# A change to a kernel

A Trainium2 kernel in raw Bass. Each change is traced through the code before it is run; then its result is given, and at the end why.

## The inputs

From the reference program:

~~~python
D_MODEL = 1024
BATCH = 1
SEQ = 512
DEPTH = 1
MIX_WIDTH = D_MODEL
POOL_WIDTH = D_MODEL // 4
POOL_WINDOWS = (2, 4, 8, 16)
POOL_GROUP = POOL_WIDTH // len(POOL_WINDOWS)
HEAD_DIM = 64
ATTN_WIDTH = MIX_WIDTH - POOL_WIDTH
N_HEADS = ATTN_WIDTH // HEAD_DIM
DILATED_CONFIGS = ((128, 1), (512, 4), (2048, 16))
BLOCK = 128
ROPE_THETA = 10000.0
IN_WIDTH = POOL_WIDTH + 3 * ATTN_WIDTH
_FF_RAW = -(-8 * D_MODEL // 3)
D_FF = ((_FF_RAW + 255) // 256) * 256
EPS = 1e-6
DEPTH_2 = 2
CHUNK = 64
N_MIXERS = 2
RET_HEADS = 4
RET_QK_DIM = 256
RET_V_DIM = 512
RET_IN = 2 * RET_HEADS * RET_QK_DIM + 2 * RET_HEADS * RET_V_DIM
SB_HEADS = 16
SB_HEAD_DIM = D_MODEL // SB_HEADS
SB_QBLOCK = 128
FFN_HIDDEN = -(-(8 * D_MODEL) // (3 * 256)) * 256
N_RET = (DEPTH_2 + 1) // 2
N_SB = DEPTH_2 // 2
_drawn_inputs = setup_inputs
def setup_inputs(seed=0):
    out = dict(first_inputs(seed))
    for name, value in second_inputs(seed + 1).items():
        if name != "x":
            out[name + "_2"] = value
    return out
def setup_inputs(seed=0):
    import zlib
    import numpy as np
    out = dict(_drawn_inputs(seed))
    spreads = {}
    factors = {'mix_norm_2': 3.348,
     'ffn_norm_2': 4.622,
     'ret_out_norm_2': 7.667,
     'sb_q_norm_2': 99.496,
     'sb_k_norm_2': 99.315}
    for name, (base, spread) in spreads.items():
        noise = np.random.default_rng([zlib.crc32(name.encode()), seed]).standard_normal(out[name].shape)
        drawn = base * np.exp(spread * noise) if base else spread * noise
        out[name] = __import__('jax').numpy.asarray(drawn.astype(out[name].dtype))
    for name, factor in factors.items():
        out[name] = (out[name] * factor).astype(out[name].dtype)
    return out
~~~

## The kernel

This version passes the check below. Parts that the changes do not touch are left out, as marked.

~~~python
from contextlib import ExitStack
import numpy as np
import concourse.bass as bass
from concourse import mybir
P = 128
T = 512
D = 1024
DC = D // P
FF = 2816
FC = FF // P
HALF = FC // 2
POOL_TILES = 2
PAIRS1 = 6
RET_H, RET_QT, RET_VT = 4, 2, 4
# ... lines 15 to 35 left out
U_DOWN3 = U_FFN3 + 2 * FC
# ... lines 37 to 53 left out
class Unit:
    def __init__(self, first, i=0, step=0):
        assert step % 2 == 0
        self.s = first % 2
        self.m = i * (step // 2) + first // 2 if step else first // 2
        self.first = first
    def __add__(self, n):
        u = Unit(self.first + n)
        u.m = self.m + ((self.first + n) // 2 - self.first // 2)
        return u
    @property
    def index(self):
        return self.m * 2 + self.s
class Steps:
    def __init__(self, eng, sem):
        self.eng, self.sem, self.base, self.n, self.start = eng, sem, 0, 0, 0
    def at(self, index, per, but=0):
# ... lines 71 to 75 left out
    def done(self, ins):
        ins.then_inc(self.sem, 1)
        self.n += 1
    def wait(self, back=0):
        self.eng.wait_ge(self.sem, self.base + self.n - back)
def build(nc, ins, out_t):
    ctx = ExitStack()
    with ctx:
# ... lines 84 to 87 left out
        def sem(name):
            return ctx.enter_context(nc.semaphore(name))
# ... lines 90 to 92 left out
        X = sb("X", [P, DC, T])
        HH = sb("HH", [P, DC, T], F32R)
        HL = sb("HL", [P, DC, T], F32R)
        RAW = [sb(f"RAW{s}", [P, HALF, P]) for s in range(2)]
        WH = [sb(f"WH{s}", [P, HALF, P], F32R) for s in range(2)]
        WL = [sb(f"WL{s}", [P, HALF, P], F32R) for s in range(2)]
# ... lines 99 to 109 left out
        MH, ML, G1, SG, U1, HD, F = scratch([
# ... lines 111 to 124 left out
        def place(u, chunks=DC):
# ... lines 126 to 130 left out
        def back(u):
# ... lines 132 to 169 left out
        B = [ctx.enter_context(nc.psum_tensor(f"B{n}", [P, T], F32)) for n in range(8)]
        s_raw = [sem(f"raw_landed{s}") for s in range(2)]
        s_hi = sem("weights_hi")
        s_lo = sem("weights_lo")
        s_hi_used = sem("weights_hi_used")
        s_unit = sem("unit_done")
# ... lines 176 to 194 left out
        s_taken = sem("tile_taken")
# ... lines 196 to 207 left out
        s_out = sem("output_stored")
# ... lines 209 to 213 left out
        s_m = sem("mixed_ready")
# ... lines 215 to 218 left out
        def wait_unit(eng, u):
            eng.wait_ge(s_unit, u.index + 1)
        def split_hi(act, u, chunks):
# ... lines 222 to 225 left out
            if isinstance(u.m, int) and u.index in OWN:
                act.wait_ge(s_unit, OWN_FREE[u.index])
            elif not (isinstance(u.m, int) and u.index < 2):
                act.wait_ge(s_hi_used, u.index + 1 - back(u))
            if isinstance(u.m, int) and u.index == 4:
                act.wait_ge(s_lo, 3)
            act.copy(wh, raw).then_inc(s_hi, 1)
        def use_unit(pe, u, bank, chunks, xh, xl, k0=0, start=True, stop=True, before=None):
            if before is not None:
                start_unit(pe, u, bank, chunks, xh, xl, before, k0, start)
                finish_unit(pe, u, bank, chunks, xh, xl, before, k0, stop)
                return
            high_part(pe, u, bank, chunks, xh, xl, k0, start)
            low_part(pe, u, bank, chunks, xh, k0, stop)
        def high_part(pe, u, bank, chunks, xh, xl, k0=0, start=True, halfway=None, at=DC // 2):
            wh = WH[u.s]
            pe.wait_ge(s_hi, u.index + 1)
            for c in range(chunks):
                if halfway is not None and c == at:
                    halfway()
                pe.matmul(bank, wh[:, c, :], xh[:, k0 + c, :], start=(start and c == 0), stop=False)
                mm = pe.matmul(bank, wh[:, c, :], xl[:, k0 + c, :], start=False, stop=False)
            mm.then_inc(s_hi_used, 1)
        def low_part(pe, u, bank, chunks, xh, k0=0, stop=True):
            wl = WL[u.s]
            pe.wait_ge(s_lo, u.index + 1)
            for c in range(chunks):
                mm = pe.matmul(bank, wl[:, c, :], xh[:, k0 + c, :], start=False,
                               stop=(stop and c == chunks - 1))
            mm.then_inc(s_unit, 1)
        def start_unit(pe, u, bank, chunks, xh, xl, before, k0=0, start=True):
            wh, wl, lag = WH[u.s], WL[u.s], 2
            pe.wait_ge(s_hi, u.index + 1)
            for c in range(chunks - 1 + lag):
                if c < chunks - 1:
                    before(k0 + c)
                    pe.matmul(bank, wh[:, c, :], xh[:, k0 + c, :], start=(start and c == 0), stop=False)
                    pe.matmul(bank, wh[:, c, :], xl[:, k0 + c, :], start=False, stop=False)
                if c == lag:
                    pe.wait_ge(s_lo, u.index + 1)
                if c >= lag:
                    pe.matmul(bank, wl[:, c - lag, :], xh[:, k0 + c - lag, :], start=False, stop=False)
        def some_chunks(pe, u, bank, which, xh, xl, before, weights=None):
            wh, wl = weights or (WH[u.s], WL[u.s])
            if 0 in which:
                pe.wait_ge(s_hi, u.index + 1)
                pe.wait_ge(s_lo, u.index + 1)
            for c in which:
                before(c)
                pe.matmul(bank, wh[:, c, :], xh[:, c, :], start=(c == 0), stop=False)
                pe.matmul(bank, wh[:, c, :], xl[:, c, :], start=False, stop=False)
                pe.matmul(bank, wl[:, c, :], xh[:, c, :], start=False, stop=False)
        def finish_unit(pe, u, bank, chunks, xh, xl, before, k0=0, stop=True, weights=None):
            (wh, wl), c = weights or (WH[u.s], WL[u.s]), chunks - 1
            before(k0 + c)
            pe.matmul(bank, wh[:, c, :], xh[:, k0 + c, :], start=False, stop=False)
            pe.matmul(bank, wh[:, c, :], xl[:, k0 + c, :], start=False, stop=False).then_inc(s_hi_used, 1)
            pe.matmul(bank, wl[:, c, :], xh[:, k0 + c, :], start=False, stop=stop).then_inc(s_unit, 1)
# ... lines 284 to 289 stand in the diff
        a_sin = sem("a_qk_times_sine")
        a_qk = sem("a_qk_ready")
        a_vs = sem("a_v_scaled")
        a_vt = sem("a_v_turned")
        a_v = sem("a_v_ready")
        a_scores = sem("a_scores_ready")
        a_mask_start = sem("a_masking_started")
        a_masked = sem("a_scores_masked")
# ... lines 298 to 368 left out
        def _(sp):
            def load_unit(u, source, chunks):
                if isinstance(u.m, int) and (u.index in OWN or u.index in BACK):
                    sp.wait_ge(s_raw[u.s], u.m * 16)
                if not (isinstance(u.m, int) and (u.index < 2 or u.index in OWN)):
                    sp.wait_ge(s_lo, u.index + 1 - back(u))
                sp.dma_start(place(u, chunks)[0], source).then_inc(s_raw[u.s], 16)
            at = {False: 0, True: 0}
            first = 0
            for count, chunks, large in STRETCHES:
                stream = ins["w_large" if large else "w_small"].rearrange("u p (c n) -> u p c n", c=chunks)
                start = 0
                if first == 0:
                    sp.dma_start(GAINS[:], ins["gains"]).then_inc(s_gains, 16)
                    for c in (1, 2):
                        sp.dma_start(X[:, c, :], ins["x_t"][:, c, :]).then_inc(s_x_in[c], 16)
                    sp.dma_start(RAW[0][:, 4:DC, :], stream[0][:, 4:DC, :]).then_inc(s_raw[0], 16)
                    for c in (5, 7):
                        sp.dma_start(X[:, c, :], ins["x_t"][:, c, :]).then_inc(s_x_in[c], 16)
                    sp.dma_start(RAW[1][:, 0:4, :], stream[1][:, 0:4, :]).then_inc(s_raw[1], 16)
                    load_unit(Unit(2), stream[2], chunks)
                    sp.wait_ge(s_x_in[DC - 2], 16)
                    for dst, name in CONSTS:
                        sp.dma_start(dst, ins[name]).then_inc(s_const, 16)
                    sp.wait_ge(s_raw[0], Unit(2).m * 16 + 16)
                    sp.dma_start(RAW7[:], stream[4]).then_inc(s_raw[0], 16)
# ... lines 395 to 397 left out
                if first == 0:
                    with sp.Fori(start, (U_OUT1 + 6) // 2) as i:
# ... lines 400 to 404 left out
                if first == U_DOWN1:
                    with sp.Fori(0, DC - 1) as i:
# ... lines 407 to 415 left out
                if first == U_SB:
                    with sp.Fori(start, (U_LAST - U_SB) // 2) as i:
                        for n in range(2):
                            load_unit(Unit(first + n, i, 2), stream[i * 2 + (at[large] + n)], chunks)
                    sp.wait_ge(b_later, (2 * PAIRS3 - 2) * 3)
                    sp.wait_ge(s_raw[0], Unit(U_LAST - 2).m * 16 + 16)
                    sp.dma_start(RAW4[:], stream[at[large] + U_LAST - U_SB]).then_inc(s_raw[0], 16)
                    load_unit(Unit(U_LAST + 1), stream[at[large] + U_LAST + 1 - U_SB], chunks)
                    start = (U_LAST - U_SB) // 2 + 1
                if start < count // 2:
                    with sp.Fori(start, count // 2) as i:
                        for n in range(2):
# ... lines 428 to 437 stand in the diff
                raw, wh, wl = place(u, chunks)
                pool.wait_ge(s_hi, u.index + 1)
                if not (isinstance(u.m, int) and (u.index < 2 or u.index in OWN)):
                    pool.wait_ge(s_unit, u.index + 1 - back(u))
                pool.tensor_tensor(wl, raw, wh.bitcast(F32), ALU.subtract).then_inc(s_lo, 1)
            pool.memset(RB[:], 0.0).then_inc(s_warm, 1)
            pool.memset(UP[:], 0.0).then_inc(a_zero, 1)
            pool.memset(WA[:], 0.0).then_inc(a_zero, 1)
            pool.memset(WB[:], 0.0).then_inc(a_zero, 1)
            first = 0
            cuts = [(U_OUT1 + 6, DC), (U_FFN1 + 4 - U_OUT1 - 6, DC), (U_DOWN1 - U_FFN1 - 4, DC), (14, HALF), (2, HALF), (6, DC)]
            stretches = cuts + [(STRETCHES[2][0] - 6, DC), (U_SB - U_DOWN2, HALF), (2, DC), (U_LAST - U_SB - 2, DC),
                                (U_DOWN3 - U_LAST, DC), (U_END - U_DOWN3, HALF)]
            for count, chunks in stretches:
# ... lines 452 to 459 left out
                if first in (U_OUT1 + 6, U_DOWN1 + 14, U_RET):
                    for n in range(count):
                        if first + n < U_RET + 4 and first == U_RET:
                            continue
                        if first + n == U_RET + 4:
                            pool.wait_ge(s_sq_used, 8 * 4 + 8)
                            pool.wait_ge(s_lo, Unit(U_RET + 4).index)
# ... lines 467 to 474 left out
                if first == U_LAST:
# ... lines 476 to 478 left out
                    pool.tensor_tensor(WL4[:], RAW4[:], WH4[:].bitcast(F32), ALU.subtract).then_inc(s_lo, 1)
# ... lines 480 to 487 left out
        def _(pe):
# ... lines 489 to 497 left out
            def ready_h(which):
                return lambda k: pe.wait_ge(s_h, 8 * which + k + 1)
            def last_by_halves(n, t, units, chunks, xh, xl, banks, means):
                outs = [(B[b][:, 0:T // 2], half) for b, half in zip(banks, (FIRST, SECOND))]
                mean_first, mean_second = (B[b][:, 0:T // 2] for b in means)
                for u in units[:-1]:
                    _, wh, wl = place(u, chunks)
                    pe.wait_ge(s_hi, u.index + 1)
                    pe.wait_ge(s_lo, u.index + 1)
# ... lines 507 to 514 left out
                    mm.then_inc(s_unit, 1)
                k0, u = chunks * (len(units) - 1), units[-1]
                _, wh, wl = place(u, chunks)
                pe.wait_ge(s_hi, u.index + 1)
                pe.wait_ge(s_lo, u.index + 1)
                out, half = outs[0]
# ... lines 521 to 525 left out
                if not t:
# ... lines 527 to 530 left out
                    pe.matmul(mean_first, MEAN[:], SQ[1][:, FIRST], start=False, stop=True).then_inc(f_mean, 1)
                out, half = outs[1]
                for c in range(chunks):
                    if t and c == 5:
                        pe.wait_ge(f_added, 1)
                        pe.matmul(mean_first, MEAN[:], ACC[:, FIRST], start=True, stop=True).then_inc(f_mean, 1)
# ... lines 537 to 541 left out
                mm.then_inc(s_unit, 1)
            def second_mean(n, bank):
                if n == 3:
                    pe.wait_ge(s_sq_used, 8 * n + 8)
                    pe.matmul(B[bank][:, 0:T // 2], MEAN[:], ACC[:, SECOND], start=True, stop=True).then_inc(f_mean, 1)
                    return
                pe.wait_ge(s_squared, 8 * n + 8)
                pe.matmul(B[bank][:, 0:T // 2], MEAN[:], SQ[1][:, SECOND], start=False, stop=True).then_inc(s_sq_used, 1)
            def first_units_after_post(u0, which, n, mean):
                units = [(B[bank], *place(Unit(u0 + k))[1:]) for k, bank in enumerate((2, 3, 4))]
                pe.wait_ge(s_hi, Unit(u0 + 2).index + 1)
                pe.wait_ge(s_lo, Unit(u0 + 2).index + 1)
# ... lines 554 to 563 left out
                for c in range(BY_HALVES):
                    chunk(c, FIRST, lambda: pe.wait_ge(f_h_hi, c + 1), lambda: pe.wait_ge(f_h, c + 1), first=(c == 0))
                for c in range(DC - 2):
                    chunk(c, SECOND if c < BY_HALVES else slice(0, T), lambda: pe.wait_ge(s_h_hi, 8 * which + c + 1),
                          lambda: pe.wait_ge(s_h, 8 * which + c + 1))
                pe.wait_ge(s_h_hi, 8 * which + DC - 1)
                for bank, wh, _ in units:
                    pe.matmul(bank[:], wh[:, DC - 2, :], HH[:, DC - 2, :], start=False, stop=False)
                pe.wait_ge(s_h, 8 * which + DC - 1)
                for bank, wh, _ in units:
                    pe.matmul(bank[:], wh[:, DC - 2, :], HL[:, DC - 2, :], start=False, stop=False)
                pe.wait_ge(s_h, 8 * which + DC)
# ... lines 576 to 578 left out
                for bank, _, wl in units:
                    pe.matmul(bank[:], wl[:, DC - 2, :], HH[:, DC - 2, :], start=False, stop=False)
                    pe.matmul(bank[:], wl[:, DC - 1, :], HH[:, DC - 1, :], start=False, stop=True).then_inc(s_unit, 1)
            def ffn(f, u0, before, n=None):
                def pair(i, before=None):
                    if before is None:
                        pe.wait_ge(s_gate, i + FC * f)
                    use_unit(pe, Unit(u0, i, 2), B[0][:], DC, HH, HL, before=before)
                    if before is not None and n is not None:
                        mean_of_sum(n)
                    if before is None:
                        pe.wait_ge(s_up, i + FC * f)
                    use_unit(pe, Unit(u0 + 1, i, 2), B[1][:], DC, HH, HL)
                if before is None:
                    pe.wait_ge(s_taken, 8)
                    use_unit(pe, Unit(u0 + 3), B[5][:], DC, HH, HL)
                    high_part(pe, Unit(u0 + 4), B[0][:], DC, HH, HL, halfway=lambda: mean_of_sum(n), at=5)
                    low_part(pe, Unit(u0 + 4), B[0][:], DC, HH)
                    use_unit(pe, Unit(u0 + 5), B[1][:], DC, HH, HL)
                    pe.wait_ge(s_gate, 1)
                    use_unit(pe, Unit(u0 + 6), B[2][:], DC, HH, HL)
                    pe.wait_ge(s_up, 1)
                    use_unit(pe, Unit(u0 + 7), B[3][:], DC, HH, HL)
                else:
# ... lines 603 to 611 stand in the diff
                            use_unit(pe, Unit(u0 + per * b + q, i, 2 * per), B[b][:], chunks, xh, xl,
                                     k0=chunks * q, start=(q == 0), stop=(q == per - 1),
                                     before=before if b == 0 else None)
                if not started:
                    two(0, before)
# ... lines 617 to 624 stand in the diff
                        use_unit(pe, Unit(u0 + 6 * per + q), B[0][:], chunks, xh, xl, k0=chunks * q, start=(q == 0),
                                 stop=(q == per - 1))
                    pe.wait_ge(s_taken, 8 * o + 6)
                    last_by_halves(2 * o + 1, o, [Unit(u0 + 7 * per + q) for q in range(per)], chunks, xh, xl, *halves)
            def outputs_by_halves(o, u0, chunks, xh, xl, before):
                def two(i, before=None):
                    for q in range(2):
                        for b in range(2):
                            if before is None and q == 0:
                                pe.wait_ge(s_taken, i * 2 + (8 * o + b - 1))
                            use_unit(pe, Unit(u0 + 2 * q + b, i, 4), B[b][:], chunks, xh, xl,
                                     k0=chunks * q, start=(q == 0), stop=(q == 1),
                                     before=before if b == 0 else None)
                two(0, before)
                with pe.Fori(1, DC // 2) as i:
                    two(i)
            def ready_m1(k):
                pe.wait_ge(s_m, POOL_DONE[k] if k < POOL_TILES else PAIR_DONE[k - POOL_TILES])
            def some_out(b, which):
                if 0 in which:
# ... lines 645 to 648 left out
                some_chunks(pe, Unit(U_OUT1 + b), B[b][:], which, M1H, M1L, ready_m1)
            def finish_out(b):
                finish_unit(pe, Unit(U_OUT1 + b), B[b][:], DC, M1H, M1L, ready_m1)
            def pool_product(t):
                pe.wait_ge(p_d, t + 1)
                pe.wait_ge(s_m, PAIR_DONE[2 * t])
                pe.matmul(B[7][:], WPOOL[:, t, :], DF[:, t, :], start=True, stop=True).then_inc(p_y, 1)
            def attn_stage(j, a):
# ... lines 657 to 688 left out
                def values(a, ap):
# ... lines 690 to 694 left out
                    elif a:
                        pe.wait_ge(s_m, PAIR_DONE[a - 1])
# ... lines 697 to 749 left out
            def first_unit(u, bank):
                for c in range(DC + 2):
                    if c in (0, 4):
                        pe.wait_ge(*((s_first_hi, 1) if c == 0 else (s_hi, u.index + 1)))
                    if c in (2, 6):
                        pe.wait_ge(*((s_first_lo, 1) if c == 2 else (s_lo, u.index + 1)))
# ... lines 756 to 763 left out
                mm.then_inc(s_unit, 1)
# ... lines 765 to 777 left out
            outputs(1, U_DOWN1, 2, HALF, MH, ML, lambda k: pe.wait_ge(s_m, M_BASE[1] + k + 1), halves=((6, 5), (7, 4)))
# ... lines 779 to 786 left out
            def ret_head(h, first):
# ... lines 788 to 791 left out
                def project_v(n):
                    u = unit(n)
                    pe.wait_ge(s_hi, u.index + 1)
                    if first:
                        for k in range(2):
# ... lines 797 to 804 left out
                            if n == 2 or k == 1:
                                pe.wait_ge(s_lo, u.index + 1)
                                for kl in (k,) if n == 2 else range(2):
                                    cl = 2 * n + kl
                                    wl = WL[u.s][:, RET_VT * kl:RET_VT * (kl + 1), :]
# ... lines 810 to 812 left out
                        mm.then_inc(s_unit, 1)
                        return
                    pe.wait_ge(s_lo, u.index + 1)
                    for k in range(2):
                        c = 2 * n + k
                        wh, wl = (w[u.s][:, RET_VT * k:RET_VT * (k + 1), :] for w in (WH, WL))
                        for tb in range(TB):
                            xh, xl = (x[:, c, P * tb:P * tb + P] for x in (HH, HL))
# ... lines 821 to 825 left out
                    mm.then_inc(s_unit, 1)
                def first_v():
                    def chunk(c, blocks, ready_hi, ready, done=False):
# ... lines 829 to 831 left out
                        wh, wl = (w[u.s][:, RET_VT * (c % 2):RET_VT * (c % 2 + 1), :] for w in (WH, WL))
# ... lines 833 to 869 left out
                if first:
                    pe.wait_ge(s_taken, 8 * 2)
# ... lines 872 to 903 left out
            pe.wait_ge(s_taken, 8 * 2 - 1)
# ... lines 905 to 909 left out
            def ready_m2(k):
                if k == 4:
                    head_mean(RET_H - 1)
                pe.wait_ge(s_m, M_BASE[2] + k + 1)
            outputs_by_halves(2, U_RETO, DC, M2H, M2L, ready_m2)
            pe.wait_ge(s_taken, 8 * 3 - 1)
            ffn(1, U_FFN2, ready_h(3), n=5)
            pe.wait_ge(s_gate, 2 * FC)
            outputs(3, U_DOWN2, 2, HALF, MH, ML, lambda k: pe.wait_ge(s_m, M_BASE[3] + k + 1))
            def ready_m3(k):
                pe.wait_ge(s_m, M_BASE[4] + k + 1)
# ... lines 921 to 935 left out
            def third_lo(which):
                pe.wait_ge(s_lo, U_LAST + 1)
# ... lines 938 to 941 left out
            def stick_stage(j, jp, a, ap):
# ... lines 943 to 957 left out
                def later(h):
# ... lines 959 to 961 left out
                    def add(weights, bank, o, at, w, start=False, stop=False, parts=(SPH, SPL)):
# ... lines 963 to 971 left out
                    if j is not None:
                        pe.wait_ge(b_xlo, hd * 2 + 1)
                        add(ALL[:], b0, P, 0, 384, stop=True, parts=(XH, XL)).then_inc(b_later, 1)
                    else:
                        add(ALL[:], b0, P, T_AT[1], 384)
                        add(ALL[:], b0, 256, T_AT[2], 256)
                        add(ALL[:], b0, 384, T_AT[3], P, stop=True).then_inc(b_later, 1)
# ... lines 979 to 981 left out
                    if j is not None:
                        pe.wait_ge(b_xlo, hd * 2 + 2)
                        add(ALL[:], b1, P, 384, 256, stop=True, parts=(XH, XL)).then_inc(b_later, 1)
                    else:
                        add(ALL[:], b1, P, T_AT[2], 256)
                        add(ALL[:], b1, 256, T_AT[3], P, stop=True).then_inc(b_later, 1)
# ... lines 988 to 990 left out
                    add(ALL[:], b2, o2 + P, T_AT[3], P, stop=True).then_inc(b_later, 1)
                def values():
                    pe.wait_ge(b_w, a * 2 + 2)
                    pe.wait_ge(b_v, a + 1)
                    pe.wait_ge(s_m, a + M_BASE[4])
# ... lines 996 to 1009 left out
                def head_mean(n, bank):
# ... lines 1011 to 1013 left out
                    if a is not None:
                        pe.wait_ge(s_m, a + M_BASE[4])
# ... lines 1016 to 1036 left out
                else:
                    if first:
                        pe.wait_ge(s_taken, 8 * 4 - 1)
                        use_unit(pe, u, B[0][:], DC, HH, HL, before=ready_h(4))
                        mean_of_sum(6)
                    else:
                        pe.wait_ge(b_v, jj)
                        use_unit(pe, u, B[0][:], DC, HH, HL)
                        pe.wait_ge(b_rq, jj * 2)
                    use_unit(pe, u + 1, B[1][:], DC, HH, HL)
# ... lines 1047 to 1049 left out
                    if a is not None:
                        high_part(pe, u + 2, B[0][:], DC, HH, HL, halfway=lambda: head_mean(0, 7))
                        later(0)
                        head_mean(1, 1)
                    else:
                        high_part(pe, u + 2, B[0][:], DC, HH, HL, halfway=lambda: head_mean(1, 1), at=6)
# ... lines 1056 to 1064 left out
                        z(Z_ORDER[4:])
            stick_stage((0, 0), 0, None, None)
            stick_stage((1, 0), 1, 0, 0)
            with pe.Fori(0, PAIRS3 // 2 - 1) as i:
                stick_stage((i * 2 + 2, i + 1), 0, i * 2 + 1, 1)
                stick_stage((i * 2 + 3, i + 1), 1, i * 2 + 2, 0)
            stick_stage(None, None, PAIRS3 - 1, 1)
            outputs(4, U_OUT3, 1, DC, M3H, M3L, ready_m3, started=3)
# ... lines 1073 to 1079 stand in the diff
            def square(n, c, b, src):
                if not (n == 0 and isinstance(c, int) and c < 2):
                    act.wait_ge(s_sq_used, c + (8 * n - 1))
                act.activation(SQ[b][:], src, ACT.Square).then_inc(s_squared, 1)
            def input_hi(c, g):
                act.activation(HH[:, c, :], X[:, c, :], ACT.Copy, scale=gain(g, c)).then_inc(s_h_hi, 1)
            def sum_hi(n):
                act.wait_ge(s_sq_used, 8 * n + 8)
# ... lines 1088 to 1093 left out
            def ffn(f, u0, chunks_after, ahead=()):
                def pair(i, chunks, splits=None):
                    first, second = (Unit(u0 + 2, i, 2), Unit(u0 + 3, i, 2)) if splits is None else splits
# ... lines 1097 to 1103 left out
                    act.copy(MH[:, i, :], HD[:]).then_inc(s_m_hi, 1)
# ... lines 1105 to 1107 left out
                with act.Fori(len(ahead), FC - 1) as i:
                    pair(i, DC)
                pair(FC - 1, chunks_after)
            def outputs(o, n, u0, per, chunks, chunks_after, gain_next=None, begun=False):
                def two(i, after, begun=False, ahead=False):
                    for b in range(2):
                        c = i * 2 + b
                        splits = range(per)
                        if begun and per == 2 and b == 0:
                            splits = (1,)
                        elif begun and per == 1:
                            splits = (1,)
                        elif ahead:
                            splits = (1,) if b == 0 else ()
                        for q in splits:
                            split_hi(act, Unit(u0 + per * b + q + 2, i, 2 * per),
                                     after if per * b + q + 2 >= 2 * per else chunks)
                        if gain_next is not None:
                            act.wait_ge(s_taken, c + (8 * o + 1))
                            square(n, c, b, X[:, c, :])
                            input_hi(c, gain_next)
                act.preload_act_table_set(LOG_EXP)
                if begun:
                    two(0, chunks, begun=True)
                if begun and per == 1:
                    two(1, chunks, ahead=True)
                with act.Fori((2 if per == 1 else 1) if begun else 0, DC // 2 - 1) as i:
                    two(i, chunks)
                two(DC // 2 - 1, chunks_after)
            def outputs_post(o, n, u0, per, chunks, gain_post, ahead, behind):
                def take_square(c, b, u):
                    act.wait_ge(s_unit, u.index + 1)
                    square(n, c, b, B[b][:])
                def take(c, b):
                    act.activation(F[:, c, :], B[b][:], ACT.Copy, scale=gain(gain_post, c)).then_inc(s_taken, 1)
                def two(i):
                    for b in range(2):
                        for q in range(per):
                            split_hi(act, Unit(u0 + per * b + q + 2, i, 2 * per), chunks)
                        take_square(i * 2 + b, b, Unit(u0 + per * b + per - 1, i, 2 * per))
                        take(i * 2 + b, b)
# ... lines 1149 to 1158 left out
            def after_post(t, n, last, updated, banks, means, gain_post, g, split=None):
                b0, b1 = (B[b][:, 0:T // 2] for b in banks)
                m0, m1 = (B[b][:, 0:T // 2] for b in means)
                def hi_first(c):
                    act.wait_ge(f_x, t * BY_HALVES + c + 1)
                    act.activation(HH[:, c, FIRST], X[:, c, FIRST], ACT.Copy, scale=gain(g, c)).then_inc(f_h_hi, 1)
                act.wait_ge(f_out, t + 1)
                act.wait_ge(s_sq_used, 8 * n + 6)
                act.activation(SQ[1][:, FIRST], b0, ACT.Square).then_inc(f_squared, 1)
                act.wait_ge(f_mean, t + 1)
                act.activation(ACC[:, FIRST], m0, ACT.Ln, bias=EPSC).then_inc(f_root, 1)
                act.wait_ge(f_root, t + 1)
                act.activation(RB[:, FIRST], ACC[:, FIRST], ACT.Exp, scale=-0.5).then_inc(f_rb, 1)
                hi_first(0)
                act.wait_ge(s_unit, last + 1)
                act.activation(SQ[1][:, SECOND], b1, ACT.Square).then_inc(s_squared, 1)
# ... lines 1175 to 1180 left out
                act.activation(ACC[:, SECOND], m1, ACT.Ln, bias=EPSC).then_inc(s_root, 1)
                act.wait_ge(s_root, n + 1)
                act.activation(RB[:, SECOND], ACC[:, SECOND], ACT.Exp, scale=-0.5).then_inc(s_rb, 1)
                hi_first(3)
                act.activation(F[:, DC - 1, FIRST], b0, ACT.Copy, scale=gain(gain_post, DC - 1))
                act.activation(F[:, DC - 1, SECOND], b1, ACT.Copy, scale=gain(gain_post, DC - 1)).then_inc(s_taken, 1)
                for c in range(DC):
                    half = SECOND if c < BY_HALVES else slice(0, T)
                    act.wait_ge(s_x_new, updated + c + 1)
                    act.activation(HH[:, c, half], X[:, c, half], ACT.Copy, scale=gain(g, c)).then_inc(s_h_hi, 1)
                    if split is not None and c in (4, 6):
                        split_hi(act, split + (c - 4) // 2, DC)
                    act.activation(SQ4[:, c, :], X[:, c, :], ACT.Square).then_inc(s_squared, 1)
            small = ins["w_small"].rearrange("u p (c n) -> u p c n", c=DC)
            act.dma_start(X[:, 0, :], ins["x_t"][:, 0, :]).then_inc(s_x_in[0], 16)
            act.preload_act_table_set(LOG_EXP)
            act.dma_start(RAW[0][:, 0:4, :], small[0][:, 0:4, :]).then_inc(s_first, 16)
            for c in (3, 4, 6):
                act.dma_start(X[:, c, :], ins["x_t"][:, c, :]).then_inc(s_x_in[c], 16)
# ... lines 1200 to 1212 left out
            for c in range(DC):
                act.activation(SQ4[:, c, :], X[:, c, :], ACT.Square).then_inc(s_squared, 1)
# ... lines 1215 to 1219 left out
            def pool_scale(t):
                act.wait_ge(p_y, t + 1)
                if t:
                    act.wait_ge(s_m, POOL_DONE[t - 1])
# ... lines 1224 to 1315 left out
            def ret_head(h):
# ... lines 1317 to 1343 left out
                act.wait_ge(s_unit, unit(3).index + 1)
# ... lines 1345 to 1489 left out
            stick_stage((1, 0), 1, 0, 0)
            with act.Fori(0, PAIRS3 // 2 - 1) as i:
                stick_stage((i * 2 + 2, i + 1), 0, i * 2 + 1, 1)
                stick_stage((i * 2 + 3, i + 1), 1, i * 2 + 2, 0)
            last_hi()
            stick_stage(None, None, PAIRS3 - 1, 1)
            outputs(4, 7, U_OUT3, 1, DC, DC, gain_next=G_FFN3, begun=True)
            sum_hi(7)
# ... lines 1498 to 1503 stand in the diff
            def zero_sum(n):
                dve.memset(ACC[:], 0.0).then_inc(s_zeroed, 1)
            def add_square(n, c, b):
                dve.wait_ge(s_squared, c + (8 * n + 1))
                dve.wait_ge(s_zeroed, SUMS[n])
                if not (n == 0 and isinstance(c, int) and c == 0):
                    dve.wait_ge(s_sq_used, c + 8 * n)
                dve.tensor_tensor(ACC[:], ACC[:], SQ[b][:], ALU.add).then_inc(s_sq_used, 1)
            def input_lo(which, c, g):
                dve.wait_ge(s_h_hi, c + (8 * which + 1))
                dve.scalar_tensor_tensor(out=HL[:, c, :], in0=X[:, c, :], scalar=gain(g, c),
# ... lines 1515 to 1518 left out
            def ffn(f, u0, banks=()):
                def pair(i, gate, up):
                    wait_unit(dve, Unit(u0, i, 2))
                    dve.tensor_tensor(G1[:], gate, RB[:], ALU.mult).then_inc(s_gate, 1)
                    wait_unit(dve, Unit(u0 + 1, i, 2))
                    dve.tensor_tensor(U1[:], up, RB[:], ALU.mult).then_inc(s_up, 1)
                    dve.wait_ge(s_silu, i + (FC * f + 1))
                    dve.wait_ge(s_up, i + (FC * f + 1))
                    dve.tensor_tensor(HD[:], SG[:], U1[:], ALU.mult).then_inc(s_hidden, 1)
                    dve.wait_ge(s_m_hi, i + (M_BASE[[1, 3, 5][f]] + 1))
                    dve.wait_ge(s_hidden, i + (FC * f + 1))
                    dve.tensor_tensor(ML[:, i, :], HD[:], MH[:, i, :].bitcast(F32), ALU.subtract).then_inc(s_m, 1)
                for n, (gate, up) in enumerate(banks):
# ... lines 1532 to 1538 stand in the diff
                        if not post:
                            wait_unit(dve, Unit(u0 + (2 + b if by_halves else per * b + per - 1), i, 2 * per))
                            dve.tensor_tensor(X[:, c, :], X[:, c, :], B[banks[b]][:], ALU.add).then_inc(s_taken, 1)
                        if n is not None:
                            add_square(n, c, b)
                        if g is not None:
                            dve.wait_ge(s_taken, c + (8 * o + 1))
                            input_lo(which, c, g)
                if n is not None:
                    zero_sum(n)
                def update(c, bank):
                    wait_unit(dve, Unit(u0 + c))
                    dve.tensor_tensor(X[:, c, :], X[:, c, :], B[bank][:], ALU.add).then_inc(s_taken, 1)
                def rest(c):
                    add_square(n, c, c % 2)
                    input_lo(which, c, g)
                if third is not None:
                    for c, bank in enumerate((0, 1, third[0])):
                        update(c, bank)
                    rest(0)
                    rest(1)
# ... lines 1560 to 1567 stand in the diff
                dve.wait_ge(s_sum_hi, MEANS[n] - 1)
                dve.tensor_tensor(ACCL[:], ACC[:], ACCH[:].bitcast(F32), ALU.subtract).then_inc(s_sum_lo, 1)
            def add_squares(n):
                for c in range(1, DC):
                    dve.wait_ge(s_squared, 8 * n + c + 1)
                    if c == 1:
                        dve.tensor_tensor(ACC[:], SQ4[:, 0, :], SQ4[:, 1, :], ALU.add).then_inc(s_sq_used, 2)
                    else:
                        dve.wait_ge(s_sq_used, 8 * n + c)
                        dve.tensor_tensor(ACC[:], ACC[:], SQ4[:, c, :], ALU.add).then_inc(s_sq_used, 1)
            def weights_lo(u):
                raw, wh, wl = place(u)
                dve.wait_ge(s_hi, u.index + 1)
                dve.wait_ge(s_unit, u.index + 1 - back(u))
                dve.wait_ge(s_lo, u.index)
                dve.tensor_tensor(wl, raw, wh.bitcast(F32), ALU.subtract).then_inc(s_lo, 1)
            def after_post(t, base, which, g, n, root, lows={}):
                def scale(c, half, done):
                    dve.tensor_tensor(F[:, c, half], F[:, c, half], RB[:, half], ALU.mult).then_inc(done, 1)
                def update(c, half, done):
                    dve.tensor_tensor(X[:, c, half], X[:, c, half], F[:, c, half], ALU.add).then_inc(done, 1)
                def lo(c, half, done):
                    dve.scalar_tensor_tensor(out=HL[:, c, half], in0=X[:, c, half], scalar=gain(g, c),
                                             in1=HH[:, c, half].bitcast(F32), op0=ALU.mult,
                                             op1=ALU.subtract).then_inc(done, 1)
                def scale_first(c):
                    scale(c, FIRST, f_f)
                def update_first(c):
                    dve.wait_ge(f_f, t * BY_HALVES + c + 1)
                    update(c, FIRST, f_x)
                def lo_first(c):
                    dve.wait_ge(f_x, t * BY_HALVES + c + 1)
                    dve.wait_ge(f_h_hi, t * BY_HALVES + c + 1)
                    lo(c, FIRST, f_h)
                def rest(c):
                    return SECOND if c < BY_HALVES else slice(0, T)
                def scale_rest(c):
                    if c == DC - 1:
                        dve.wait_ge(s_taken, base + DC)
# ... lines 1607 to 1610 left out
                def lo_rest(c):
                    dve.wait_ge(s_x_new, base + c + 1)
                    dve.wait_ge(s_h_hi, 8 * which + c + 1)
                    lo(c, rest(c), s_h)
                def add_last(half, done):
                    dve.tensor_tensor(ACC[:, half], ACC[:, half], SQ[1][:, half], ALU.add).then_inc(done, 1)
# ... lines 1617 to 1651 left out
            for c in range(DC):
# ... lines 1653 to 1659 left out
                if c == 3:
                    dve.wait_ge(s_raw[0], 16)
                    dve.wait_ge(s_hi, 1)
                    dve.tensor_tensor(WL[0][:, 4:DC, :], RAW[0][:, 4:DC, :], WH[0][:, 4:DC, :].bitcast(F32),
                                      ALU.subtract).then_inc(s_lo, 1)
# ... lines 1665 to 1680 left out
            def take_pools():
                for t in range(POOL_TILES):
                    dve.wait_ge(s_unit, t + 1)
# ... lines 1684 to 1694 left out
            def attn_stage(j, a):
# ... lines 1696 to 1704 left out
                def rotate(n):
# ... lines 1706 to 1710 left out
                    dve.tensor_tensor((QT1, KT1)[n][:, jp, :], RT[:, 0, :], RT[:, 1, :], ALU.add).then_inc(a_qk, 1)
# ... lines 1712 to 1716 left out
                def mixed_lo(a):
                    dve.wait_ge(s_m_hi, PAIR_DONE[a])
                    dst = a + POOL_TILES
                    dve.tensor_tensor(M1L[:, dst, :], B[7][:], M1H[:, dst, :].bitcast(F32),
                                      ALU.subtract).then_inc(s_m, 1)
                def pool_lo(t):
                    dve.wait_ge(s_m_hi, POOL_DONE[t])
                    dve.tensor_tensor(M1L[:, t, :], YT[:], M1H[:, t, :].bitcast(F32), ALU.subtract).then_inc(s_m, 1)
# ... lines 1725 to 1823 left out
            def ret_head(h):
# ... lines 1825 to 1828 left out
                def rotate(n, dst):
# ... lines 1830 to 1840 left out
                    dve.tensor_tensor(dst[:, 1, :], dst[:, 1, :], TA[:], ALU.add).then_inc(r_qk, 1)
                    dve.wait_ge(r_qk, h * 4 + 2 * n + 2)
                def scale(n, bank, dst, done):
                    wait_unit(dve, unit(n))
                    dve.tensor_tensor(dst[:], B[bank][:], RB[:], ALU.mult).then_inc(done, 1)
                def add_squares(d):
                    dve.wait_ge(r_sq, h * RET_VT + d + 1)
                    if d == 1:
                        dve.tensor_tensor(ACC[:], SQ[0][:], SQ[1][:], ALU.add).then_inc(r_acc, 1)
                    else:
                        dve.wait_ge(r_acc, h * 3 + d - 1)
                        dve.tensor_tensor(ACC[:], ACC[:], SQ[d % 2][:], ALU.add).then_inc(r_acc, 1)
# ... lines 1853 to 1872 left out
            def lo(h, d):
                t = h * RET_VT + d
                dve.wait_ge(s_m_hi, t + (M_BASE[2] + 1))
                dve.wait_ge(r_p, t + 1)
                dve.tensor_tensor(M2L[:, t, :], O2[:, d, :], M2H[:, t, :].bitcast(F32), ALU.subtract).then_inc(s_m, 1)
# ... lines 1878 to 1890 left out
            def stick_stage(j, jp, a, ap):
# ... lines 1892 to 1894 left out
                def take_z(h):
                    full, rest = ((2, 3), (5, 6))[h]
                    for n, (sb_, bank, at) in enumerate(((0, full, 0), (1, rest, 0), (3, rest, 384), (2, 4, 256 * h))):
# ... lines 1898 to 1900 left out
                        dve.scalar_tensor_tensor(out=ZS[:, h, T_AT[sb_]:T_AT[sb_] + w], in0=B[bank][:, at:at + w],
                                                 scalar=0.125, in1=MASK[:, 0:w], op0=ALU.mult,
                                                 op1=ALU.add).then_inc(b_zs, 1)
# ... lines 1904 to 1909 left out
                def softplus(h):
                    hd = a * 2 + h
                    dve.wait_ge(b_lg, hd + 1)
                    dve.scalar_tensor_tensor(out=SP[:, h, :], in0=ZS[:, h, :], scalar=0.0, in1=LG[:, h, :],
                                             op0=ALU.max, op1=ALU.add).then_inc(b_sp, 1)
# ... lines 1915 to 1919 left out
                def add_blocks(h):
                    hd = a * 2 + h
                    dve.wait_ge(b_lo, hd + 1)
                    dve.tensor_tensor(SP[:, h, 1152:1280], SP[:, h, 1152:1280], SP[:, h, 896:1024],
                                      ALU.add).then_inc(b_sum, 1)
                    dve.wait_ge(b_sum, hd * 2 + 1)
                    dve.tensor_tensor(SP[:, h, 640:896], SP[:, h, 640:896], SP[:, h, 1024:1280],
                                      ALU.add).then_inc(b_sum, 1)
# ... lines 1928 to 1942 left out
                def mixed_lo(a):
                    dve.wait_ge(s_m_hi, a + (M_BASE[4] + 1))
                    dve.tensor_tensor(M3L[:, a, :], B[7][:], M3H[:, a, :].bitcast(F32), ALU.subtract).then_inc(s_m, 1)
# ... lines 1946 to 2017 left out
            stick_stage((0, 0), 0, None, None)
            dve.wait_ge(b_mask, 16)
            stick_stage((1, 0), 1, 0, 0)
            with dve.Fori(0, PAIRS3 // 2 - 1) as i:
                stick_stage((i * 2 + 2, i + 1), 0, i * 2 + 1, 1)
                stick_stage((i * 2 + 3, i + 1), 1, i * 2 + 2, 0)
            stick_stage(None, None, PAIRS3 - 1, 1)
            outputs(4, 7, U_OUT3, 1, False, 5, G_FFN3, third=(5, 6))
# ... lines 2026 to 2032 stand in the diff
    def angles(half, index):
        freqs = np.power(np.float32(10000.0), (-(np.arange(half) / half)).astype(np.float32)).astype(np.float32)
        return (t.astype(np.float32) * freqs[index]).astype(np.float32).astype(np.float64)
    a1 = angles(32, p % 32)
    out["cos1"], out["sin1"] = np.cos(a1), np.where(p & 32, 1.0, -1.0) * np.sin(a1)
    a2 = angles(P, p)
    out["cos2"], out["sin2"] = np.cos(a2), np.sin(a2)
    dist = T - P + p - t
# ... lines 2041 to 2057 left out
def halves(tiles):
# ... lines 2059 to 2071 left out
        for base, per in ((0, RET_QT), (nq, RET_QT), (2 * nq + nv, RET_VT)):
# ... lines 2073 to 2103 left out
def kernel(**inputs):
# ... lines 2105 to 2109 left out
    ins = {k.removeprefix("in_"): nc.dram_tensor(k, a.shape, mybir.dt.from_np(a.dtype), kind="ExternalInput").ap()
           for k, a in arrays.items()}
    out_t = nc.dram_tensor("out_t", (P, DC, T), F32, kind="ExternalOutput").ap()
# ... lines 2113 to 2116 left out
~~~

## The check

Each version is built for the chip and then run in the instruction-level simulator with its race detector on. The run must end, and the outputs must be finite and agree with the reference within bounds. A version can fail by a data race, a semaphore race, a deadlock, NaN or inf, wrong values, a read of memory that it has not written, or a refusal by the build. The simulator fills memory that was never written with NaN and refuses most reads of bytes that still belong to an earlier tile.

## Change 1, to the kernel above

~~~diff
--- before.py
+++ after.py
@@ -284,6 +284,8 @@
         BY_HALVES = 4
         FIRST, SECOND = slice(0, T // 2), slice(T // 2, T)
         block = ctx.enter_context(nc.Block())
+        e_first = sem("last_output_first_half")
+        e_taken = sem("last_x_first_half")
         M_BASE = [0, DC, DC + FC, DC + FC + 16, DC + 2 * FC + 16, DC + 2 * FC + 16 + PAIRS3]
         a_cos = sem("a_qk_times_cosine")
         a_swapped = sem("a_qk_halves_swapped")
@@ -428,10 +430,12 @@
                             load_unit(Unit(first + n, i, 2), stream[i * 2 + (at[large] + n)], chunks)
                 first += count
                 at[large] += count
-            for c in range(DC):
+            for c in range(DC - 1):
                 sp.wait_ge(s_taken, 8 * 5 + c + 1)
                 sp.dma_start(out_t[:, c, :], X[:, c, :]).then_inc(s_out, 16)
-            sp.wait_ge(s_out, 16 * DC)
+            sp.wait_ge(s_taken, 8 * 5 + DC)
+            sp.dma_start(out_t[:, DC - 1, SECOND], X[:, DC - 1, SECOND]).then_inc(s_out, 16)
+            sp.wait_ge(s_out, 16 * DC + 16)
         @block.gpsimd
         def _(pool):
             def split_lo(u, chunks):
@@ -603,9 +607,23 @@
                     pair(0, before)
                 with pe.Fori(4 if before is None else 1, FC) as i:
                     pair(i)
-            def outputs(o, u0, per, chunks, xh, xl, before, started=0, halves=None):
-                def two(i, before=None, back=1):
-                    for b in range(2):
+            def last_output(o, u0, chunks, xh, xl):
+                whole, u = 5, Unit(u0 + 2 * DC - 1)
+                pe.wait_ge(s_taken, 8 * o + DC - 2)
+                use_unit(pe, Unit(u.index - 1), B[1][:], chunks, xh, xl, stop=False)
+                high_part(pe, u, B[1][:], chunks, xh, xl, k0=chunks, start=False)
+                wl = WL[u.s]
+                pe.wait_ge(s_lo, u.index + 1)
+                for c in range(whole):
+                    pe.matmul(B[1][:], wl[:, c, :], xh[:, chunks + c, :], start=False, stop=False)
+                for half, done in ((FIRST, e_first), (SECOND, s_unit)):
+                    for c in range(whole, chunks):
+                        mm = pe.matmul(B[1][:, half], wl[:, c, :], xh[:, chunks + c, half], start=False,
+                                       stop=(c == chunks - 1), skip_group_check=(half is SECOND))
+                    mm.then_inc(done, 1)
+            def outputs(o, u0, per, chunks, xh, xl, before, started=0, halves=None, last=False):
+                def two(i, before=None, back=1, banks=2):
+                    for b in range(banks):
                         if before is None:
                             pe.wait_ge(s_taken, i * 2 + (8 * o + b - back))
                         for q in range(per):
@@ -617,8 +635,11 @@
                 if started > 2:
                     use_unit(pe, Unit(u0 + 3), B[6][:], chunks, xh, xl)
                     two(2, back=3)
-                with pe.Fori(3 if started > 2 else 1, DC // 2 - (1 if halves else 0)) as i:
+                with pe.Fori(3 if started > 2 else 1, DC // 2 - (1 if halves or last else 0)) as i:
                     two(i)
+                if last:
+                    two(DC // 2 - 1, banks=1)
+                    last_output(o, u0, chunks, xh, xl)
                 if halves:
                     pe.wait_ge(s_taken, 8 * o + 5)
                     for q in range(per):
@@ -1073,7 +1094,7 @@
             pe.wait_ge(s_taken, 8 * 5 - 1)
             ffn(2, U_FFN3, ready_h(5), n=7)
             pe.wait_ge(s_gate, 3 * FC)
-            outputs(5, U_DOWN3, 2, HALF, MH, ML, lambda k: pe.wait_ge(s_m, M_BASE[5] + k + 1))
+            outputs(5, U_DOWN3, 2, HALF, MH, ML, lambda k: pe.wait_ge(s_m, M_BASE[5] + k + 1), last=True)
         @block.scalar
         def _(act):
             EPSC = GAINS[:, G_EPS:G_EPS + 1]
@@ -1498,6 +1519,8 @@
             root(7)
             ffn(2, U_FFN3, HALF)
             outputs(5, None, U_DOWN3, 2, HALF, 0)
+            act.wait_ge(e_taken, 1)
+            act.dma_start(out_t[:, DC - 1, FIRST], X[:, DC - 1, FIRST]).then_inc(s_out, 16)
         @block.vector
         def _(dve):
             steps = Steps(dve, s_dve)
@@ -1532,7 +1555,7 @@
                     pair(n, B[gate][:], B[up][:])
                 with dve.Fori(len(banks), FC) as i:
                     pair(i, B[0][:], B[1][:])
-            def outputs(o, n, u0, per, post, which=None, g=None, by_halves=False, third=None):
+            def outputs(o, n, u0, per, post, which=None, g=None, by_halves=False, third=None, last=False):
                 def two(i, banks=(0, 1)):
                     for b in range(2):
                         c = i * 2 + b
@@ -1560,8 +1583,15 @@
                     update(3, third[1])
                     rest(2)
                     rest(3)
-                with dve.Fori(0 if third is None else 2, DC // 2 - (1 if post else 0)) as i:
+                with dve.Fori(0 if third is None else 2, DC // 2 - (1 if post or last else 0)) as i:
                     two(i)
+                if last:
+                    wait_unit(dve, Unit(u0 + per * (DC - 1) - 1))
+                    dve.tensor_tensor(X[:, DC - 2, :], X[:, DC - 2, :], B[0][:], ALU.add).then_inc(s_taken, 1)
+                    dve.wait_ge(e_first, 1)
+                    dve.tensor_tensor(X[:, DC - 1, FIRST], X[:, DC - 1, FIRST], B[1][:, FIRST], ALU.add).then_inc(e_taken, 1)
+                    wait_unit(dve, Unit(u0 + per * DC - 1))
+                    dve.tensor_tensor(X[:, DC - 1, SECOND], X[:, DC - 1, SECOND], B[1][:, SECOND], ALU.add).then_inc(s_taken, 1)
                 if post:
                     add_square(n, DC - 2, 0)
             def sum_lo(n):
@@ -2026,7 +2056,7 @@
             sum_lo(7)
             rnorm(7)
             ffn(2, U_FFN3)
-            outputs(5, None, U_DOWN3, 2, False)
+            outputs(5, None, U_DOWN3, 2, False, last=True)
 def tables():
     p, t = np.arange(P)[:, None], np.arange(T)[None, :]
     out = {"ident": np.eye(P), "mean": np.full((P, P), 1.0 / D)}
~~~

### Trace

1. The hunks, in diff order.
 - Two semaphores are added, `e_first` and `e_taken`.
 - SP stores `out_t` chunks 0 to 6 whole and only `SECOND` of chunk 7. It then waits for `16 * DC + 16` on `s_out`.
 - PE gains `last_output`, which fills `B[1]` for chunk 7. Its final low-weight matmuls are split by columns, with increments on `e_first` and `s_unit`.
 - PE `outputs` gains `last`, and `two` gains `banks`.
 - The PE loop bound drops by one when `last` is set, and the tail runs `two(DC // 2 - 1, banks=1)` followed by `last_output`.
 - The PE call for output 5 sets `last=True`.
 - ACT, after `outputs(5, ...)`, waits on `e_taken` and stores `FIRST` of chunk 7.
 - DVE `outputs` gains `last`. Its loop is shortened, and chunk 6 is followed by chunk 7 in two adds that read `B[1][:, FIRST]` and `B[1][:, SECOND]`.
 - The DVE call for output 5 sets `last=True`.

2. The PE loop. `with pe.Fori(3 if started > 2 else 1, DC // 2 - (1 if halves or last else 0))` runs i = 1, 2 with `started=0`, covering chunks 2 to 5, and `two(0, before)` covers 0 and 1. `two(3, banks=1)` covers chunk 6. Its wait is 3*2 + (40 + 0 - 1) = 45 on `s_taken`, which chunk 4's add reaches, so bank 0 is free. Its units are `Unit(u0 + q, 3, 4)`, that is u0+12 and u0+13. `last_output` takes u0+14 and u0+15. No unit is skipped or repeated.

3. `last_output` waits `8 * o + DC - 2` = 46, reached after chunk 5's add from bank 1. The former wait for i=3, b=1 was 6 + 40 + 1 - 1 = 46, so reuse of bank 1 is protected as before.

4. Do the weight handshakes still count properly? `use_unit` on `Unit(u.index - 1)` gives one `s_hi_used` and one `s_unit`. `high_part` on u gives one `s_hi_used`, and the second half's `mm.then_inc(done, 1)` gives the last `s_unit`. The `s_lo` wait is kept, at `u.index + 1`. With `HALF` = 22/2 = 11 and k0=11, `chunks + c` reaches 21, inside the 22 chunks of `MH`. Counts and indices agree.

5. Is the arithmetic complete? Unit u0+14 starts the accumulation on all 512 columns, and `high_part` adds with `start=False`. Low chunks 0 to 4 cover all columns, and 5 to 10 cover `FIRST`, then `SECOND`. Every product lands once. No later start flag clears the bank's bits, so every later product accumulates. `skip_group_check` is passed for `SECOND`, whose writes come after `FIRST` set stop. How the builder treats that flag is not decided by any printed line, and no refusal follows from it.

6. The DVE side. The Fori runs i = 0, 1, 2 (chunks 0 to 5). Chunk 6 waits for `Unit(u0 + 2*7 - 1)` = u0+13, the unit that finishes bank 0, and raises `s_taken` to 47. `FIRST` waits `e_first >= 1` and raises `e_taken`. `SECOND` waits for `Unit(u0 + 15)` and raises `s_taken` to 48. PE needs 46 before `last_output`, which chunk 5 supplies, so no circular wait exists.

7. The stores. SP waits 41 to 47 for chunks 0 to 6 and 48 for `SECOND`. ACT's store waits `e_taken >= 1`, the completion of the add that writes those bytes. The increments are 7*16 + 16 + 16 = 144, and `16 * DC + 16` is 144. The wait demands the complete total from both queues, so no partial mix can meet it. The two chunk 7 stores have disjoint column ranges in X and `out_t`. ACT issues a DMA to a plain destination, which is legal there.

8. Now bank 1 between `e_first` and the last `s_unit`. PE's lines are `for half, done in ((FIRST, e_first), (SECOND, s_unit))`, with `pe.matmul(B[1][:, half], ...)`. After the sixth `FIRST` matmul (c = 10) completes, `e_first` becomes 1. PE has no wait before the six `SECOND` matmuls (c = 5 to 10), which write `B[1][:, 256:512]` on all 128 partitions.

9. DVE's line after `dve.wait_ge(e_first, 1)` reads `B[1][:, FIRST]`, columns 0 to 255 of the same tensor. `B` is eight tensors of `[P, T]` F32; 512 × 4 = 2048 bytes is exactly one PSUM bank. Both column halves therefore lie in one bank, on all four quadrants.

10. Does any line separate them? The `SECOND` add has a `wait_unit`, which orders that read after PE's final matmul. The `FIRST` add has only `e_first`, which is raised before the `SECOND` writes. PE waits on neither `e_taken` nor `s_taken` inside the split. The `FIRST` read and the `SECOND` writes are thus unordered, and overlapping them is the purpose of the split.

11. Could disjoint bytes excuse it? The Trainium skill's PSUM page says two different engines touching one bank and one 32-partition quadrant at the same time raise `PSUM_COLLISION`, and that disjoint columns of the bank still collide. Its rule is to guard by bank and quadrant, not by address. Both accesses span partitions 0 to 127, so no quadrant is spared.

12. Could timing keep them apart? Six 256-column matmuls follow the signal, directly queued on PE. DVE is idle in `wait_ge(e_first, 1)` unless chunk 6's add is still running. That add is gated by unit u0+13, and two full units of 11 chunks run on PE after it, so DVE is normally waiting already. The read begins while the six matmuls run, and the overlap is the expected schedule.

13. For contrast, `last_by_halves` puts its halves in separate banks: `outs = [(B[b][:, 0:T // 2], half) for b, half in zip(banks, (FIRST, SECOND))]`, with `halves=((6, 5), (7, 4))`. There ACT reads one bank while PE fills the other. The new code lacks this separation.

14. Weighing. Waits, unit numbers, store totals and accumulated sums all agree, so a deadlock, a semaphore race and a wrong product are unlikely. The group flag is a small uncertainty at build. The fault met first is PE writing the second half of bank 1 while DVE reads the first half, with nothing ordering them. The forecast is a PSUM bank conflict reported as a data race.

Verdict before the run: it fails with a data race (chance of passing: 12 in 100).

### Result

The version failed with a data race.

~~~text
PsumBankConflict: PSUM bank conflict (core 0): DVE READ(B1) and the earlier PE WRITE(B1) both use PSUM bank 1, partitions 0-31, and nothing orders them: the earlier instruction is PE instruction #8625 and engine DVE is only synchronized with PE instructions through #8619.
Prior Instruction I-5761 :  PE Matmult out=[dt.float32@B1_set+256:[[512, 128], [1, 256]]] in=[dt.float32r@MH_set+11008:[[11264, 128], [1, 256]], dt.float32r@WL1_set+1280:[[1408, 128], [1, 128]]] start_tensor_calc=False stop_tensor_calc=True tile_size=(128, 128) tile_position=(0, 0)  update:S[unit_done]++1
Current Instruction I-9564 : DVE TensorTensor wait:S[last_output_first_half]>=1 out=[dt.float32@X_set+3584:[[4096, 128], [1, 256]]] in=[dt.float32@X_set+3584:[[4096, 128], [1, 256]], dt.float32@B1_set:[[512, 128], [1, 256]]] op=AluOpType.add  update:S[last_x_first_half]++1
~~~

## Trying a fix

Step 10 found it. `e_first`, the DVE wait, covers PE through #8619, the last `FIRST` matmul; #8625, six later, is the last `SECOND` matmul, updating `unit_done`. Both accesses use bank 1. The second half needs its own bank throughout.

~~~diff
--- before.py
+++ after.py
@@ -609,16 +609,24 @@
                     pair(i)
             def last_output(o, u0, chunks, xh, xl):
-                whole, u = 5, Unit(u0 + 2 * DC - 1)
+                whole, outs = 5, ((B[1][:, FIRST], FIRST, e_first), (B[2][:, SECOND], SECOND, s_unit))
                 pe.wait_ge(s_taken, 8 * o + DC - 2)
-                use_unit(pe, Unit(u.index - 1), B[1][:], chunks, xh, xl, stop=False)
-                high_part(pe, u, B[1][:], chunks, xh, xl, k0=chunks, start=False)
-                wl = WL[u.s]
-                pe.wait_ge(s_lo, u.index + 1)
-                for c in range(whole):
-                    pe.matmul(B[1][:], wl[:, c, :], xh[:, chunks + c, :], start=False, stop=False)
-                for half, done in ((FIRST, e_first), (SECOND, s_unit)):
+                for q in range(2):
+                    u = Unit(u0 + 2 * DC - 2 + q)
+                    wh, wl, k0 = WH[u.s], WL[u.s], chunks * q
+                    pe.wait_ge(s_hi, u.index + 1)
+                    for c in range(chunks):
+                        for out, half, _ in outs:
+                            pe.matmul(out, wh[:, c, :], xh[:, k0 + c, half], start=(q == 0 and c == 0), stop=False)
+                            mm = pe.matmul(out, wh[:, c, :], xl[:, k0 + c, half], start=False, stop=False)
+                    mm.then_inc(s_hi_used, 1)
+                    pe.wait_ge(s_lo, u.index + 1)
+                    for c in range(whole if q else chunks):
+                        for out, half, _ in outs:
+                            mm = pe.matmul(out, wl[:, c, :], xh[:, k0 + c, half], start=False, stop=False)
+                    if q == 0:
+                        mm.then_inc(s_unit, 1)
+                for out, half, done in outs:
                     for c in range(whole, chunks):
-                        mm = pe.matmul(B[1][:, half], wl[:, c, :], xh[:, chunks + c, half], start=False,
-                                       stop=(c == chunks - 1), skip_group_check=(half is SECOND))
+                        mm = pe.matmul(out, wl[:, c, :], xh[:, k0 + c, half], start=False, stop=(c == chunks - 1))
                     mm.then_inc(done, 1)
             def outputs(o, u0, per, chunks, xh, xl, before, started=0, halves=None, last=False):
@@ -1592,5 +1600,5 @@
                     dve.tensor_tensor(X[:, DC - 1, FIRST], X[:, DC - 1, FIRST], B[1][:, FIRST], ALU.add).then_inc(e_taken, 1)
                     wait_unit(dve, Unit(u0 + per * DC - 1))
-                    dve.tensor_tensor(X[:, DC - 1, SECOND], X[:, DC - 1, SECOND], B[1][:, SECOND], ALU.add).then_inc(s_taken, 1)
+                    dve.tensor_tensor(X[:, DC - 1, SECOND], X[:, DC - 1, SECOND], B[2][:, SECOND], ALU.add).then_inc(s_taken, 1)
                 if post:
                     add_square(n, DC - 2, 0)
~~~

After `e_first`, PE writes only `B[2]`, while DVE reads `B[1]`. Each half starts and stops its own group, and `s_hi_used` and `s_unit` still rise once per unit. The new risk is an earlier reader of `B[2]`; the feed-forward waits and `s_taken` at 46 put PE behind earlier DVE and ACT reads. A second fault in the split stores remains possible, but their total of 144 agrees. Chance of passing: 90 in 100.

The patched version passed the check.

The pass confirms that the two-bank split builds, runs without a race and keeps the sums right; the patched version was not run on a chip. The patch cures the fault and keeps the early `FIRST` add and store. It takes a second bank and gives up the full-width matmuls: units u0+14 and u0+15 now take 132 matmuls instead of 72. The forecast's claim that `B[2]` is behind earlier ACT reads rests partly on left-out lines.

## Why change 1 failed

The Trainium skill's PSUM page decides the case: two engines on one bank and quadrant need ordering, even at disjoint columns. Before the change DVE added chunk 7 whole after `wait_unit` on its last unit, and PE made no later write to bank 1.

A chip would be harmed whenever the accesses overlap: the page reports `PSUM_COLLISION`, with mostly wrong data for colliding reads. Not run on a chip.

The trace in hindsight. The forecast was right, and by the right cause; steps 8 to 11 decided it and hold. Step 12's claim that overlap is the expected schedule is an estimate of timing that the message does not test; it reports only that nothing orders the pair. Step 5's doubt about `skip_group_check` is settled as far as the build goes: the failing version was built and simulated up to the conflict. The patched version does not need the flag, since each half has its own group in its own bank. It passed with the store total and increments of steps 4, 6 and 7 unchanged.

To carry over. When an accumulation is split by columns so that one engine may read the first half early, check that the half still being written lies in another PSUM bank, or that its later writes wait for the read. A semaphore on the finished columns does not order the later writes in that bank.
